# A change to a kernel

A Trainium2 kernel in Tile for eight cores. Each change is traced through the code before it is run; then its result is given, and at the end why.

## The inputs

From the reference program:

~~~python
D_MODEL = 1024
BATCH = 1
SEQ = 512
DEPTH = 1
SSM_EXPAND = 2
SSM_D_INNER = SSM_EXPAND * D_MODEL
SSM_HEAD_DIM = 64
SSM_N_HEADS = SSM_D_INNER // SSM_HEAD_DIM
SSM_N_GROUPS = 8
SSM_D_STATE = 128
SSM_CHUNK = 128
SSM_CONV_DIM = SSM_D_INNER + 2 * SSM_N_GROUPS * SSM_D_STATE
GDN_HEAD_K = 128
GDN_HEAD_V = 128
GDN_N_QK_HEADS = D_MODEL // GDN_HEAD_K
GDN_N_V_HEADS = 2 * GDN_N_QK_HEADS
GDN_KEY_DIM = GDN_N_QK_HEADS * GDN_HEAD_K
GDN_VAL_DIM = GDN_N_V_HEADS * GDN_HEAD_V
GDN_CHUNK = 64
GDN_CONV_DIM = 2 * GDN_KEY_DIM + GDN_VAL_DIM
CONV_K = 4
MLP_HIDDEN = 4 * D_MODEL
EPS = 1e-6
IN_SPLIT_SIZES = (SSM_D_INNER, SSM_CONV_DIM, SSM_N_HEADS, GDN_CONV_DIM, GDN_VAL_DIM,
                  GDN_N_V_HEADS, GDN_N_V_HEADS, D_MODEL, D_MODEL)
IN_PROJ_DIM = sum(IN_SPLIT_SIZES)
kernel_name = "hybrid_ssd_gdn_sandwich_adaln_block"
_first_inputs = setup_float32
_narrow_inputs = setup_float32
~~~

The reference program's inputs, by name, type and shape, before any split over the cores:

~~~text
x: bfloat16 [1, 512, 1024]
c: bfloat16 [1, 1024]
w_ada: bfloat16 [1, 1024, 6144]
b_ada: bfloat16 [1, 6144]
norm_mix_pre: bfloat16 [1, 1024]
norm_mix_post: bfloat16 [1, 1024]
w_in: bfloat16 [1, 1024, 14400]
ssm_conv_w: bfloat16 [1, 4, 4096]
ssm_conv_b: bfloat16 [1, 4096]
ssm_dt_bias: bfloat16 [1, 32]
ssm_A_log: bfloat16 [1, 32]
ssm_D: bfloat16 [1, 32]
ssm_norm_w: bfloat16 [1, 2048]
gdn_conv_w: bfloat16 [1, 4, 4096]
gdn_dt_bias: bfloat16 [1, 16]
gdn_A_log: bfloat16 [1, 16]
gdn_norm_w: bfloat16 [1, 128]
w_ssm_up: bfloat16 [1, 2048, 1024]
w_gdn_up: bfloat16 [1, 2048, 1024]
w_out: bfloat16 [1, 1024, 1024]
norm_mlp_pre: bfloat16 [1, 1024]
norm_mlp_post: bfloat16 [1, 1024]
w_mlp_up: bfloat16 [1, 1024, 4096]
w_mlp_down: bfloat16 [1, 4096, 1024]
~~~

## The kernel

This version passes the check below.

~~~python
import numpy as np
import ml_dtypes
import concourse.bass as bass
from concourse import mybir
BF = mybir.dt.bfloat16
F32 = mybir.dt.float32
U8 = mybir.dt.uint8
ACT = mybir.ActivationFunctionType
ALU = mybir.AluOpType
GROUPS = [list(range(8))]
EPS = 1e-6
S8 = ("core_a", "core_b", "hbm")
O_Z, O_X, O_B, O_C, O_DT = 0, 2048, 4096, 5120, 6144
O_Q, O_K, O_V, O_ZG, O_BG, O_AG, O_GS, O_GG = 6176, 7200, 8224, 10272, 12320, 12336, 12352, 13376
def input_shard_spec():
    return {
        "ssm_dt_bias": (None, S8), "ssm_A_log": (None, S8), "ssm_D": (None, S8),
        "gdn_dt_bias": (None, S8), "gdn_A_log": (None, S8), "ssm_norm_w": (None, S8),
        "w_mlp_up": (None, None, S8), "w_mlp_down": (None, S8, None),
    }
def _consts():
    i = np.arange(128)
    k, s = i[:, None], i[None, :]
    ident = (k == s)
    upper = (k <= s)
    lower = (k > s)
    ones = np.ones((128, 128))
    nstrict = -(k > s).astype(np.float32)
    em = np.zeros((128, 4, 2, 128))
    for r in range(8):
        for a in range(16):
            for t in range(4):
                for h in range(2):
                    em[r * 16 + a, t, h, h * 64 + t * 16 + a] = 1
    cb = np.concatenate([m.astype(np.float32) for m in (ident, upper, lower, ones, nstrict)] + [em.reshape(128, 1024)], 1)
    msk = np.zeros((128, 14, 128), np.uint8)
    for l in range(7):
        b = 1 << l
        m = ((k // b) % 2 == 1) & (s // b == k // b - 1)
        msk[:, 2 * l] = m
        msk[:, 2 * l + 1] = m.T
    pair = ((k % 64) == (s % 64)).astype(np.float32)
    half = np.zeros((128, 2, 128), np.float32)
    half[:, 0, :64] = 1
    half[:, 1, 64:] = 1
    cf = np.concatenate([ident.astype(np.float32), pair, half.reshape(128, 256)], 1).astype(np.float32)
    return cb.astype(ml_dtypes.bfloat16), msk.reshape(128, 14 * 128), cf
def kernel(tc, ins, outs):
    nc = tc.nc
    V, A, P, T = nc.vector, nc.scalar, nc.gpsimd, nc.tensor
    PW = nc.gpsimd
    out = outs[0]
    cb_np, msk_np, cf_np = _consts()
    cb_d = nc.inline_tensor(cb_np, name="cst_bf")
    mk_d = nc.inline_tensor(msk_np, name="cst_u8")
    cf_d = nc.inline_tensor(cf_np, name="cst_f32")
    pid = nc.sync.partition_id()
    pidg = nc.gpsimd.partition_id()
    with tc.sbuf_pool(name="ar", bufs=1) as AR, tc.sbuf_pool(name="w", bufs=1) as W, tc.sbuf_pool(name="sm", bufs=2) as SM, \
            tc.psum_pool(name="pa", bufs=3) as PA, tc.psum_pool(name="pb", bufs=3) as PB, tc.psum_pool(name="pc", bufs=2) as PC:
        S0 = 68 * 1024 + 256
        def at(off_kb, shape, dt, name):
            return AR.tile(shape, dt, name=name, offset=int(off_kb * 1024))
        def sat(off_kb, shape, dt, name):
            return AR.tile(shape, dt, name=name, offset=S0 + int(off_kb * 1024))
        def psa(dt=F32, n=512):
            return PA.tile([128, n], dt, name="psa", tag="psa")
        def psc(dt=F32, n=512):
            return PC.tile([128, n], dt, name="psc", tag="psc")
        def psb(dt=F32, n=512):
            return PB.tile([128, n], dt, name="psb", tag="psb")
        ctiny = W.tile([128, 8], F32, name="ctiny")
        V.memset(ctiny[:, 0:1], EPS)
        V.memset(ctiny[:, 1:2], 1.0)
        V.memset(ctiny[:, 2:6], -0.5)
        V.memset(ctiny[:, 6:7], EPS * EPS * 128)
        c_eps, c_one, c_mh, c_ee = ctiny[:, 0:1], ctiny[:, 1:2], ctiny[:, 2:6], ctiny[:, 6:7]
        xt = [at(12 + 2 * t, [128, 1024], BF, f"xt{t}") for t in range(4)]
        cT = W.tile([128, 8], BF, name="cT")
        wada = at(0, [128, 8, 3, 256], BF, "wada")
        bT = W.tile([128, 3, 2], BF, name="bT")
        mpre = W.tile([128, 8], BF, name="mpre")
        pida = nc.scalar.partition_id()
        def ada_load(j):
            nc.sync.dma_start(out=wada[:, :, j, :],
                              in_=ins["w_ada"][0][:, bass.ds(pid * 256 + j * 2048, 256)].rearrange("(k p) c -> p k c", p=128))
        def bada_load(j):
            nc.scalar.dma_start(out=bT[:, j, :], in_=ins["b_ada"][0, bass.ds(pida * 256 + j * 2048, 256)].rearrange("(h p) -> p h", p=128))
        nc.sync.dma_start(out=cT[:], in_=ins["c"][0].rearrange("(k p) -> p k", p=128))
        bada_load(0)
        cb = W.tile([128, cb_np.shape[1]], BF, name="cb")
        nc.scalar.dma_start(out=cb[:, 0:640], in_=cb_d[:, 0:640])
        nc.scalar.dma_start(out=mpre[:], in_=ins["norm_mix_pre"][0].rearrange("(k p) -> p k", p=128))
        A.preload_act_table_set("natural_log_exp_and_others")
        ada_load(0)
        for t in range(4):
            nc.sync.dma_start(out=xt[t][:], in_=ins["x"][0, t * 128:(t + 1) * 128, :])
        cf = W.tile([128, cf_np.shape[1]], F32, name="cf")
        ident, upper, lower, ones, nstrict = [cb[:, i * 128:(i + 1) * 128] for i in range(5)]
        em = cb[:, 640:1664].rearrange("p (i h m) -> p i h m", i=4, h=2)
        identf, pair = cf[:, 0:128], cf[:, 128:256]
        half = cf[:, 256:512].rearrange("p (h m) -> p h m", h=2)
        crow = W.tile([128, 128], BF, name="crow")
        rows = W.tile([128, 128], BF, name="rows")
        V.memset(crow[:], 0.0)
        P.memset(rows[:], 0.0)
        R_SCW, R_GCW, R_SCB = 0, 16, 32
        R_MPOST, R_LPRE, R_LPOST, R_SNW, R_GNW = 0, 8, 16, 24, 26
        scw, gcw = ins["ssm_conv_w"][0], ins["gdn_conv_w"][0]
        def two(src, n):
            return src.rearrange("t (b c) -> t b c", b=2)[:, :, bass.ds(pidg * n, n)]
        for r, n, src in (
                (R_GCW, 8, two(gcw[:, 0:2048], 128)),
                (R_GCW + 8, 8, gcw[:, bass.ds(pidg * 256 + 2048, 256)].rearrange("t (b c) -> t b c", b=2)),
                (R_SCW, 8, scw[:, bass.ds(pidg * 256, 256)].rearrange("t (b c) -> t b c", b=2)),
                (R_SCW + 8, 8, two(scw[:, 2048:4096], 128)),
                (R_SCB, 2, ins["ssm_conv_b"][0:1, bass.ds(pidg * 256, 256)].rearrange("o (a c) -> (o a) c", c=128)),
                (R_SCB + 2, 2, two(ins["ssm_conv_b"][0:1, 2048:4096], 128))):
            nc.gpsimd.dma_start(out=crow[r:r + n, :], in_=src)
        def conv_row(ti):
            return (R_SCW if ti < 4 else R_GCW) + ((ti % 4) // 2) * 8 + ti % 2
        vec = W.tile([128, 16], BF, name="vec")
        for off, n, nm in ((0, 2, "gdn_dt_bias"), (2, 4, "ssm_dt_bias"), (6, 2, "gdn_A_log"), (8, 4, "ssm_A_log")):
            nc.sync.dma_start(out=vec[:, off:off + n], in_=ins[nm][0:1, :].broadcast_to([128, n]))
        win = ins["w_in"][0]
        def wload(name, n, off, o):
            t = at(o, [128, 8, n], BF, name)
            nc.sync.dma_start(out=t[:], in_=win[:, bass.ds(pid * n + off, n)].rearrange("(k p) c -> p k c", p=128))
            return t
        wsm = at(20, [128, 8, 8], BF, "wsm")
        for o, n, off in ((0, 2, O_AG), (2, 4, O_DT), (6, 2, O_BG)):
            nc.sync.dma_start(out=wsm[:, :, o:o + n], in_=win[:, bass.ds(pid * n + off, n)].rearrange("(k p) c -> p k c", p=128))
        wk = wload("wk", 128, O_K, 20.25)
        wq = wload("wq", 128, O_Q, 22.25)
        wv = wload("wv", 256, O_V, 24.25)
        mk = W.tile([128, 14, 128], U8, name="mk")
        nc.sync.dma_start(out=mk[:], in_=mk_d[:, :].rearrange("p (a b) -> p a b", a=14))
        wB = wload("wB", 128, O_B, 28.25)
        wC = wload("wC", 128, O_C, 30.25)
        wx = wload("wx", 256, O_X, 32.25)
        nc.sync.dma_start(out=vec[:, 12:16], in_=ins["ssm_D"][0:1, :].broadcast_to([128, 4]))
        wz = wload("wz", 256, O_Z, 48)
        wzg = wload("wzg", 256, O_ZG, 52)
        ada_load(1)
        ada_load(2)
        wgs = wload("wgs", 128, O_GS, 56)
        wgg = wload("wgg", 128, O_GG, 58)
        nc.sync.dma_start(out=cb[:, 640:1664], in_=cb_d[:, 640:1664])
        nc.sync.dma_start(out=cf[:], in_=cf_d[:, :])
        xo = sat(22, [64, 1024], BF, "xo")
        nc.sync.dma_start(out=xo[:], in_=ins["x"][0, bass.ds(pid * 64, 64), :])
        for r, n, src in (
                (R_GNW, 1, ins["gdn_norm_w"][0:1, :]),
                (R_SNW, 2, ins["ssm_norm_w"][0].rearrange("(a c) -> a c", c=128)),
                (R_MPOST, 8, ins["norm_mix_post"][0].rearrange("(a c) -> a c", c=128)),
                (R_LPRE, 8, ins["norm_mlp_pre"][0].rearrange("(a c) -> a c", c=128)),
                (R_LPOST, 8, ins["norm_mlp_post"][0].rearrange("(a c) -> a c", c=128))):
            nc.sync.dma_start(out=rows[r:r + n, :], in_=src)
        wguB = W.tile([128, 8, 1024], BF, name="wguB")
        wguA = at(0, [128, 8, 1024], BF, "wguA")
        def wgu_load(t, q):
            for hf in range(2):
                nc.sync.dma_start(out=t[:, hf * 4:hf * 4 + 4, :], in_=ins["w_gdn_up"][0, q * 1024 + hf * 512:q * 1024 + hf * 512 + 512, :].rearrange("(k p) c -> p k c", p=128))
        wgu_load(wguB, 1)
        wguk = [wguA[:, k, :] for k in range(8)] + [wguB[:, k, :] for k in range(8)]
        def exchange(dst, src, stream=None, **kw):
            with tc.collective(replica_groups=GROUPS, shared_outs=[dst], sems=1, stream=stream) as cc:
                (recv,) = cc.sems
                inc = cc.remote_dma_broadcast_einops(dst, src, remote_sem=recv, **kw)
                cc.wait_inc(recv, inc, acquire=[dst])
        with tc.manual_schedule(engines={mybir.EngineType.PE, mybir.EngineType.Activation, mybir.EngineType.DVE, mybir.EngineType.Pool}):
            cs = SM.tile([128, 8], F32, name="cs")
            A.activation(cs[:], cT[:], ACT.Exp, scale=-1.0)
            V.tensor_scalar_add(cs[:], cs[:], 1.0)
            V.reciprocal(cs[:], cs[:])
            cact = SM.tile([128, 8], BF, name="cact")
            V.tensor_mul(cact[:], cs[:], cT[:])
            def mod_part(j0, n, name):
                ps = psb(F32, 8)
                for j in range(j0, j0 + n):
                    for hf in range(2):
                        c_ = (j - j0) * 2 + hf
                        for k in range(8):
                            T.matmul(ps[:, c_:c_ + 1], wada[:, k, j, hf * 128:hf * 128 + 128], cact[:, k:k + 1], start=k == 0, stop=k == 7)
                loc = W.tile([128, 2 * n], F32, name=name + "l")
                V.tensor_add(loc[:], ps[:, 0:2 * n], bT[:, j0:j0 + n, :].rearrange("p j h -> p (j h)"))
                full = W.tile([128, 8, 2 * n], F32, name=name)
                exchange(full[:], loc[:], repeat="R p f -> S p R f")
                return full
            hT = at(60, [128, 8, 512], BF, "hT")
            tps = [(psa if k < 2 else psc)(BF, 1024) for k in range(4)]
            xss = [SM.tile([128, 1], F32, name=f"ss{t}") for t in range(4)]
            xrs = [SM.tile([128, 1], F32, name=f"rs{t}") for t in range(4)]
            def x_sq(t):
                junk = sat(6 + 2 * t, [128, 1024], BF, f"junk{t}")
                if t % 2 == 0:
                    A.activation(junk[:], xt[t][:], ACT.Square, scale=1.0 / 32, accum_out=xss[t][:])
                else:
                    V.scalar_tensor_tensor(junk[:], xt[t][:], 1.0 / 1024, xt[t][:], ALU.mult, ALU.mult, accum_out=xss[t][:])
                P.tensor_scalar(xss[t][:], xss[t][:], EPS, 0.0, ALU.add, ALU.add)
                P.tensor_tensor(xrs[t][:], xss[t][:], c_mh[:, 0:1], ALU.pow)
            def x_tr(t):
                xn = sat(2 + 2 * (t % 2), [128, 1024], BF, f"xn{t}")
                V.tensor_scalar_mul(xn[:], xt[t][:], xrs[t][:])
                for k in range(8):
                    T.transpose(tps[k // 2][:, (k % 2) * 512 + t * 128:(k % 2) * 512 + t * 128 + 128], xn[:, k * 128:(k + 1) * 128], ident)
            modA = mod_part(0, 1, "modA")
            hps = psb()
            def heat(n):
                for _ in range(n):
                    T.matmul(hps[:], ident, cb[:, 0:512], start=True, stop=True)
            heat(8)
            x_sq(0)
            x_sq(1)
            x_sq(2)
            x_tr(0)
            x_sq(3)
            x_tr(1)
            x_tr(2)
            x_tr(3)
            heat(3)
            def bc(ap, n):
                return ap.unsqueeze(1).broadcast_to([128, n, ap.shape[-1]])
            eA = SM.tile([128, 6], F32, name="eA")
            A.activation(eA[:], vec[:, 6:12], ACT.Exp)
            sh1 = W.tile([128, 8], F32, name="sh1")
            S1 = W.tile([128, 8], F32, name="S1")
            V.scalar_tensor_tensor(S1[:], modA[:, 4:8, :].rearrange("p r h -> p (r h)"), 1.0, mpre[:], ALU.add, ALU.mult)
            V.tensor_copy(sh1[:], modA[:, 0:4, :].rearrange("p r h -> p (r h)"))
            def evict(k, act):
                src = tps[k // 2][:, (k % 2) * 512:(k % 2) * 512 + 512]
                if act:
                    A.activation(hT[:, k, :], src, ACT.Identity, bias=sh1[:, k:k + 1], scale=S1[:, k:k + 1])
                else:
                    V.tensor_scalar(hT[:, k, :], src, S1[:, k:k + 1], sh1[:, k:k + 1], ALU.mult, ALU.add)
            for k in (0, 1, 4):
                evict(k, True)
            for k in (2, 3, 6, 7, 5):
                evict(k, False)
            cr_ps = psb(BF, 128)
            T.transpose(cr_ps[:], crow[:], ident)
            cprm = W.tile([128, 128], BF, name="cprm")
            V.tensor_copy(cprm[:], cr_ps[:])
            cpb = W.tile([128, 4], F32, name="cpb")
            V.tensor_copy(cpb[:], cr_ps[:, R_SCB:R_SCB + 4])
            dg = at(36.25, [128, 8, 4, 128], BF, "dg")
            def mk_dg(ti, eng):
                r = conv_row(ti)
                cw = cprm[:, r:r + 8].rearrange("p (j b) -> p j b", b=2)[:, :, 0:1].broadcast_to([128, 4, 128])
                eng.tensor_tensor(dg[:, ti], bc(ident, 4), cw, ALU.mult)
            mk_dg(5, V)
            mk_dg(4, V)
            TT = sat(14, [128, 4, 2, 128], BF, "TT")
            RR = sat(16, [128, 4, 2, 128], BF, "RR")
            for g in range(2):
                V.tensor_copy(TT[:, 2 * g:2 * g + 2].rearrange("p c h l -> p (c h) l"), bc(ident, 4))
                V.tensor_copy(RR[:, 2 * g:2 * g + 2].rearrange("p c h l -> p (c h) l"), bc(ident, 4))
            def proj(wt, off):
                ps = psa()
                for i, k in enumerate((0, 2, 3, 1, 6, 7, 4, 5)):
                    T.matmul(ps[:], wt[:, k, off:off + 128], hT[:, k, :], start=i == 0, stop=i == 7)
                return ps
            coff = {"kT": 18, "qT": 19, "vT0": 20, "vT1": 21, "kn": 22, "qn": 23, "BT": 28, "CT": 29, "xT0": 30, "xT1": 31}
            def conv_in(ps, ti):
                ci = SM.tile([128, 516], BF, name="ci", bufs=3)
                V.memset(ci[:, 0:4], 0.0)
                if ti >= 4:
                    V.tensor_copy(ci[:, 4:516], ps[:])
                else:
                    A.copy(ci[:, 4:516], ps[:])
                return ci
            def conv_mm(ci, ti, name):
                p2 = psa()
                for j in range(4):
                    T.matmul(p2[:], dg[:, ti, j, :], ci[:, j + 1:j + 513], start=j == 0, stop=j == 3)
                return p2
            def conv_out(p2, ti, name):
                o = sat(coff[name], [128, 512], BF, name)
                if ti < 4:
                    A.activation(o[:], p2[:], ACT.Silu, bias=cpb[:, ti:ti + 1])
                else:
                    A.activation(o[:], p2[:], ACT.Silu)
                return o
            def conv(wt, off, ti, name):
                return conv_out(conv_mm(conv_in(proj(wt, off), ti), ti, name), ti, name)
            pk = proj(wk, 0)
            sps = psb()
            for c in range(4):
                for k in range(8):
                    T.matmul(sps[:, c * 8:c * 8 + 8], hT[:, k, c * 128:(c + 1) * 128], wsm[:, k, :], start=k == 0, stop=k == 7)
            pq = proj(wq, 0)
            sv = sps[:, 0:32].rearrange("p (c e) -> p c e", e=8)
            raw = SM.tile([128, 4, 6], F32, name="raw")
            V.tensor_tensor(raw[:], sv[:, :, 0:6], bc(vec[:, 0:6], 4), ALU.add)
            ax = SM.tile([128, 4, 6], F32, name="ax")
            V.scalar_tensor_tensor(ax[:], raw[:], -1.0, raw[:], ALU.mult, ALU.max)
            A.activation(ax[:], ax[:], ACT.Exp, scale=-1.0)
            A.activation(ax[:], ax[:], ACT.Ln, bias=c_one)
            sp = W.tile([128, 4, 6], F32, name="sp")
            V.scalar_tensor_tensor(sp[:], raw[:], 0.0, ax[:], ALU.max, ALU.add)
            av = W.tile([128, 4, 6], F32, name="av")
            V.scalar_tensor_tensor(av[:], sp[:], -1.0, bc(eA[:], 4), ALU.mult, ALU.mult)
            beta = W.tile([128, 4, 2], F32, name="beta")
            A.activation(beta[:], sv[:, :, 6:8], ACT.Exp, scale=-1.0)
            V.tensor_scalar_add(beta[:], beta[:], 1.0)
            V.reciprocal(beta[:], beta[:])
            avb = W.tile([128, 24], BF, name="avb")
            V.tensor_copy(avb[:, 0:8].rearrange("p (c h) -> p c h", h=2), av[:, :, 0:2])
            V.tensor_copy(avb[:, 8:24].rearrange("p (c h) -> p c h", h=4), av[:, :, 2:6])
            wps = psb()
            T.matmul(wps[:, 0:24], lower, avb[:], start=True, stop=True)
            T.matmul(wps[:, 24:48], upper, avb[:], start=True, stop=True)
            wsE = W.tile([128, 48], F32, name="wsE")
            A.activation(wsE[:], wps[:, 0:48], ACT.Exp)
            wsG, wsS = wsE[:, 0:8].rearrange("p (c h) -> p c h", h=2), wsE[:, 8:24].rearrange("p (c h) -> p c h", h=4)
            ecG = wsE[:, 24:32].rearrange("p (c h) -> p c h", h=2)
            ck = conv_in(pk, 5)
            DTg = sat(40, [128, 4, 2, 128], BF, "DTg")
            EBg = sat(42, [128, 4, 2, 128], BF, "EBg")
            DTs = sat(44, [128, 4, 4, 128], BF, "DTs")
            EBs = sat(48, [128, 4, 4, 128], BF, "EBs")
            DN = sat(0, [128, 4, 2, 128], BF, "DN")
            def masked(eng, t, mask, lo):
                eng.tensor_tensor(t[:], bc(mask, 8), avb[:, lo:lo + 8].unsqueeze(2).broadcast_to([128, 8, 128]), ALU.mult)
                return t
            def decay(dst, st, src, q, pool=psb):
                d = pool()
                T.matmul(d[:], st, src[:, q * 4:q * 4 + 4, :].rearrange("p a l -> p (a l)"), start=True, stop=True)
                A.activation(dst, d[:], ACT.Exp)
            fl = lambda t, c, n: t[:, c:c + n].rearrange("p c h l -> p (c h l)")
            aU = masked(V, sat(32, [128, 8, 128], BF, "aU"), upper, 0)
            aL = masked(P, sat(34, [128, 8, 128], BF, "aL"), lower, 0)
            mk_dg(6, P)
            mk_dg(7, P)
            p2k = conv_mm(ck, 5, "kT")
            cq = conv_in(pq, 4)
            p2q = conv_mm(cq, 4, "qT")
            pv0 = proj(wv, 0)
            kT = conv_out(p2k, 5, "kT")
            qT = conv_out(p2q, 4, "qT")
            def tok_sumsq(src, name):
                sq = SM.tile([128, 512], BF, name="sq")
                V.tensor_mul(sq[:], src[:], src[:])
                ps = psb(F32, 4)
                for c in range(4):
                    T.matmul(ps[:, c:c + 1], sq[:, c * 128:(c + 1) * 128], ones[:, 0:1], start=True, stop=True)
                o = W.tile([128, 4], F32, name=name)
                V.tensor_scalar_add(o[:], ps[:], EPS)
                return o
            ksq = tok_sumsq(kT, "ksq")
            rk2 = W.tile([128, 4], F32, name="rk2")
            V.reciprocal(rk2[:], ksq[:])
            rk1 = W.tile([128, 4], F32, name="rk1")
            P.tensor_tensor(rk1[:], ksq[:], c_mh, ALU.pow)
            def e2(ap):
                return ap.unsqueeze(2).broadcast_to([128, 4, 2])
            bk2 = W.tile([128, 4, 2], F32, name="bk2")
            V.tensor_tensor(bk2[:], beta[:], e2(rk2[:]), ALU.mult)
            NA = sat(2, [128, 4, 2, 128], BF, "NA")
            AT = sat(4, [128, 4, 2, 128], BF, "AT")
            QE = sat(6, [128, 4, 2, 128], BF, "QE")
            VB = sat(8, [128, 4, 2, 128], BF, "VB")
            KBE = sat(10, [128, 4, 2, 128], BF, "KBE")
            KD = sat(12, [128, 4, 2, 128], BF, "KD")
            def b2(ap, n=2):
                return ap.unsqueeze(1).broadcast_to([128, n, 128])
            def dmm(st, src, q, pool):
                d = pool()
                T.matmul(d[:], st, src[:, q * 4:q * 4 + 4, :].rearrange("p a l -> p (a l)"), start=True, stop=True)
                return d
            dN = [dmm(upper, aL, q, psb) for q in range(2)]
            for q in range(2):
                A.activation(fl(DN, 2 * q, 2), dN[q][:], ACT.Exp)
            kk = psc()
            for c in range(4):
                T.matmul(kk[:, c * 128:(c + 1) * 128], kT[:, c * 128:(c + 1) * 128], kT[:, c * 128:(c + 1) * 128], start=True, stop=True)
            kkm = SM.tile([128, 4, 128], BF, name="kkm", bufs=1)
            V.tensor_tensor(kkm[:], kk[:].rearrange("p (c l) -> p c l", c=4), bc(nstrict, 4), ALU.mult)
            for c in range(4):
                for h in range(2):
                    V.scalar_tensor_tensor(NA[:, c, h, :], DN[:, c, h, :], bk2[:, c, h:h + 1], kkm[:, c, :], ALU.mult, ALU.mult)
            qk = psc()
            for c in range(4):
                T.matmul(qk[:, c * 128:(c + 1) * 128], kT[:, c * 128:(c + 1) * 128], qT[:, c * 128:(c + 1) * 128], start=True, stop=True)
            for q in range(2):
                decay(fl(DTg, 2 * q, 2), lower, aU, q)
            for q in range(2):
                decay(fl(EBg, 2 * q, 2), ones, aU, q)
            qkm = sat(36, [128, 4, 128], BF, "qkm")
            V.tensor_tensor(qkm[:], qk[:].rearrange("p (c l) -> p c l", c=4), bc(upper, 4), ALU.mult)
            be2 = W.tile([128, 4, 2], F32, name="be2")
            P.tensor_tensor(be2[:], bk2[:], ecG, ALU.mult)
            bv = W.tile([128, 4, 2], F32, name="bv")
            P.tensor_tensor(bv[:], beta[:], e2(rk1[:]), ALU.mult)
            Dc = W.tile([128, 2], F32, name="Dc")
            for i in range(2):
                for hh in range(2):
                    P.tensor_copy(Dc[hh * 64:hh * 64 + 64, i:i + 1], vec[hh * 64:hh * 64 + 64, 12 + 2 * i + hh:13 + 2 * i + hh])
        aUs = [masked(P, sat(28 + 2 * i, [128, 8, 128], BF, f"aUs{i}"), upper, 8 + 8 * i) for i in range(2)]
        for ti in (2, 3, 0, 1):
            mk_dg(ti, P)
        for j in (1, 2):
            bada_load(j)
        modB = mod_part(1, 2, "modB")
        wgu_load(wguA, 0)
        wup = W.tile([128, 8, 512], BF, name="wup")
        nc.sync.dma_start(out=wup[:], in_=ins["w_mlp_up"][0].rearrange("(k p) c -> p k c", p=128))
        prob = lambda t, g: t[:, 2 * g:2 * g + 2].rearrange("p c h l -> p (c h) l")
        for l in range(7):
            for g in range(2):
                n_, t_, r_ = prob(NA, g), prob(TT, g), prob(RR, g)
                p1 = psb()
                p1v = p1[:].rearrange("p (a l) -> p a l", a=4)
                if l == 0:
                    V.copy_predicated(t_, b2(mk[:, 0, :], 4), n_)
                    for q in range(4):
                        T.matmul(p1v[:, q, :], n_[:, q, :], ident, start=True, stop=True)
                    V.copy_predicated(r_, b2(mk[:, 1, :], 4), p1v)
                    continue
                for q in range(4):
                    T.matmul(p1v[:, q, :], n_[:, q, :], r_[:, q, :], start=True, stop=True)
                pp = SM.tile([128, 4, 128], BF, name="pp")
                A.activation(pp[:], p1v, ACT.Copy)
                p2 = psb()
                p2v = p2[:].rearrange("p (a l) -> p a l", a=4)
                for q in range(4):
                    T.matmul(p2v[:, q, :], t_[:, q, :], pp[:, q, :], start=True, stop=True)
                if l < 6:
                    p3 = psb()
                    p3v = p3[:].rearrange("p (a l) -> p a l", a=4)
                    for q in range(4):
                        T.matmul(p3v[:, q, :], pp[:, q, :], t_[:, q, :], start=True, stop=True)
                V.copy_predicated(r_, b2(mk[:, 2 * l + 1, :], 4), p2v)
                if l < 6:
                    V.copy_predicated(t_, b2(mk[:, 2 * l, :], 4), p3v)
        qsq = tok_sumsq(qT, "qsq")
        V.tensor_scalar_mul(qsq[:], qsq[:], EPS * 128)
        with tc.manual_schedule(engines={mybir.EngineType.Activation}):
            for c in range(4):
                decay(fl(DTs, c, 1), lower, aUs[c // 2], c % 2, psc)
                decay(fl(EBs, c, 1), ones, aUs[c // 2], c % 2, psc)
            pv1 = proj(wv, 128)
            vT = [conv_out(conv_mm(conv_in(pv0, 6), 6, "vT0"), 6, "vT0")]
            vT.append(conv_out(conv_mm(conv_in(pv1, 7), 7, "vT1"), 7, "vT1"))
        for c in range(4):
            sl = slice(c * 128, (c + 1) * 128)
            V.tensor_tensor(AT[:, c], DTg[:, c], b2(qkm[:, c, :]), ALU.mult)
            tp = psc(BF, 384)
            T.transpose(tp[:, 0:128], kT[:, sl], ident)
            T.transpose(tp[:, 128:256], vT[0][:, sl], ident)
            T.transpose(tp[:, 256:384], vT[1][:, sl], ident)
            for h in range(2):
                if c > 0:
                    A.activation(KBE[:, c, h, :], tp[:, 0:128], ACT.Copy, scale=be2[:, c, h:h + 1])
                if c < 3:
                    A.activation(KD[:, c, h, :], tp[:, 0:128], ACT.Copy, scale=wsG[:, c, h:h + 1])
                A.activation(VB[:, c, h, :], tp[:, 128 + h * 128:256 + h * 128], ACT.Copy, scale=bv[:, c, h:h + 1])
        for c in range(1, 4):
            P.tensor_tensor(QE[:, c], EBg[:, c], b2(qT[:, c * 128:(c + 1) * 128]), ALU.mult)
        ST = [[W.tile([128, 128], BF, name=f"ST{h}_{i}") for i in range(2)] for h in range(2)]
        oT = [sat(24 + h, [128, 512], BF, f"oT{h}") for h in range(2)]
        for c in range(4):
            for h in range(2):
                if c > 0:
                    wp = psb(F32, 128)
                    T.matmul(wp[:], KBE[:, c, h, :], RR[:, c, h, :], start=True, stop=True)
                    wT = SM.tile([128, 128], BF, name="wT")
                    A.mul(wT[:], wp[:], -1.0)
                vp = psb(F32, 128)
                T.matmul(vp[:], RR[:, c, h, :], VB[:, c, h, :], start=True, stop=c == 0)
                if c > 0:
                    T.matmul(vp[:], wT[:], ST[h][c % 2][:], start=False, stop=True)
                vn = SM.tile([128, 128], BF, name="vn")
                V.tensor_copy(vn[:], vp[:])
                op = psb(F32, 128)
                if c > 0:
                    T.matmul(op[:], ST[h][c % 2][:], QE[:, c, h, :], start=True, stop=False)
                T.matmul(op[:], vn[:], AT[:, c, h, :], start=c == 0, stop=True)
                A.copy(oT[h][:, c * 128:(c + 1) * 128], op[:])
                if c < 3:
                    sp_ = psb(F32, 128)
                    T.matmul(sp_[:], KD[:, c, h, :], vn[:], start=True, stop=True)
                    nxt = ST[h][(c + 1) % 2]
                    if c == 0:
                        V.tensor_copy(nxt[:], sp_[:])
                    else:
                        V.scalar_tensor_tensor(nxt[:], ST[h][c % 2][:], EBg[:, c, h, 127:128], sp_[:], ALU.mult, ALU.add)
        pr_ps = psb(BF, 128)
        T.transpose(pr_ps[:], rows[:], ident)
        prm = W.tile([128, 128], F32, name="prm")
        V.tensor_copy(prm[:], pr_ps[:])
        BT = conv(wB, 0, 2, "BT")
        CT = conv(wC, 0, 3, "CT")
        xT = [conv(wx, 128 * i, i, f"xT{i}") for i in range(2)]
        Sst = [W.tile([128, 4, 64], BF, name=f"Sst{i}") for i in range(2)]
        ecl = W.tile([128, 4, 4, 1], BF, name="ecl")
        P.tensor_copy(ecl[:], EBs[:, :, :, 127:128])
        xds, xws, Bss = [], [], []
        for c in range(4):
            sl = slice(c * 128, (c + 1) * 128)
            cps = psc(F32, 128)
            T.matmul(cps[:], BT[:, sl], CT[:, sl], start=True, stop=True)
            cbm = SM.tile([128, 128], BF, name="cbm")
            V.tensor_mul(cbm[:], cps[:], upper)
            V.tensor_tensor(DTs[:, c], DTs[:, c], b2(cbm[:], 4), ALU.mult)
            if c > 0:
                P.tensor_tensor(EBs[:, c], EBs[:, c], b2(CT[:, sl], 4), ALU.mult)
        for c in range(4):
            sl = slice(c * 128, (c + 1) * 128)
            tp = psc(BF, 384)
            T.transpose(tp[:, 0:128], xT[0][:, sl], ident)
            T.transpose(tp[:, 128:256], xT[1][:, sl], ident)
            T.transpose(tp[:, 256:384], BT[:, sl], ident)
            xd = SM.tile([128, 4, 64], BF, name="xd", bufs=4)
            V.tensor_tensor(xd[:], tp[:, 0:256].rearrange("p (h q) -> p h q", h=4),
                            sp[:, c, 2:6].unsqueeze(2).broadcast_to([128, 4, 64]), ALU.mult)
            xds.append(xd)
            if c < 3:
                xw = SM.tile([128, 4, 64], BF, name="xw", bufs=3)
                V.tensor_tensor(xw[:], xd[:], wsS[:, c, :].unsqueeze(2).broadcast_to([128, 4, 64]), ALU.mult)
                xws.append(xw)
                Bs = SM.tile([128, 128], BF, name="Bs", bufs=3)
                A.copy(Bs[:], tp[:, 256:384])
                Bss.append(Bs)
        def ssd_chunk(c):
            sl = slice(c * 128, (c + 1) * 128)
            if c < 3:
                sps_ = psb(F32, 256)
                T.matmul(sps_[:], Bss[c][:], xws[c][:].rearrange("p h q -> p (h q)"), start=True, stop=True)
                nxt = Sst[(c + 1) % 2]
                pv = sps_[:].rearrange("p (h q) -> p h q", h=4)
                if c == 0:
                    A.copy(nxt[:], pv)
                else:
                    V.tensor_tensor(nxt[:], Sst[c % 2][:], ecl[:, c].broadcast_to([128, 4, 64]), ALU.mult)
                    V.tensor_tensor(nxt[:], nxt[:], pv, ALU.add)
            yp2 = psc(F32, 256)
            for i in range(2):
                yp = yp2[:, i * 128:i * 128 + 128]
                T.matmul(yp, dD[:, i, :], xT[i][:, sl], start=True, stop=False)
                for hh in range(2):
                    h = 2 * i + hh
                    o = yp[hh * 64:hh * 64 + 64, :]
                    T.matmul(o, xds[c][:, h, :], DTs[:, c, h, :], start=False, stop=c == 0)
                    if c > 0:
                        T.matmul(o, Sst[c % 2][:, h, :], EBs[:, c, h, :], start=False, stop=True)
            V.tensor_tensor(yz[:, :, sl], yp2[:].rearrange("p (i l) -> p i l", i=2), zs[:, :, sl], ALU.mult)
        def silu_proj(wt, dst):
            for i in range(2):
                ps = proj(wt, 128 * i)
                A.activation(dst[:, i, :], ps[:], ACT.Silu)
        ygs = W.tile([128, 8, 2, 64], BF, name="ygs")
        ygd = W.tile([128, 8, 2, 64], BF, name="ygd")
        gts = W.tile([128, 8, 2, 64], BF, name="gts")
        gdst = W.tile([128, 8, 2, 64], BF, name="gdst")
        fl3 = lambda t: t[:].rearrange("p r a t -> p r (a t)")
        v8 = lambda ap: ap.rearrange("p (s t) -> p s t", s=8)
        zs = sat(32, [128, 2, 512], BF, "zs")
        silu_proj(wz, zs)
        yz = sat(36, [128, 2, 512], BF, "yz")
        dD = SM.tile([128, 2, 128], BF, name="xw", bufs=3)
        for i in range(2):
            P.tensor_scalar(dD[:, i, :], ident, Dc[:, i:i + 1], 0.0, ALU.mult, ALU.add)
        for c in range(4):
            ssd_chunk(c)
        def rstd_bcast(ps, scale, extra):
            t = SM.tile([128, 4], F32, name="nt")
            if extra is None:
                V.tensor_scalar(t[:], ps[:], scale, EPS, ALU.mult, ALU.add)
            else:
                V.scalar_tensor_tensor(t[:], ps[:], scale, extra, ALU.mult, ALU.add)
            P.tensor_tensor(t[:], t[:], c_mh, ALU.pow)
            rb = psb()
            for c in range(4):
                dd = SM.tile([128, 128], BF, name="dd")
                if extra is None or c >= 2:
                    V.tensor_scalar_mul(dd[:], ident, t[:, c:c + 1])
                else:
                    A.mul(dd[:], ident, t[:, c:c + 1])
                T.matmul(rb[:, c * 128:(c + 1) * 128], ones, dd[:], start=True, stop=True)
            return rb
        sqs = sat(38, [128, 2, 512], BF, "sqs")
        V.tensor_mul(sqs[:], yz[:], yz[:])
        ps = psb(F32, 4)
        for c in range(4):
            for i in range(2):
                T.matmul(ps[:, c:c + 1], sqs[:, i, c * 128:(c + 1) * 128], ones[:, 0:1], start=i == 0, stop=i == 1)
        rb = rstd_bcast(ps, 1.0 / 256, None)
        yss = W.tile([128, 8, 2, 64], BF, name="yss")
        ysd = W.tile([128, 8, 2, 64], BF, name="ysd")
        for i in range(2):
            V.scalar_tensor_tensor(yss[:, :, i, :], v8(yz[:, i, :]), prm[:, R_SNW + i:R_SNW + i + 1], v8(rb[:]), ALU.mult, ALU.mult)
        exchange(fl3(ysd), fl3(yss), stream="s", rearrange="R p S f -> S p R f")
        zg = sat(26, [128, 2, 512], BF, "zg")
        silu_proj(wzg, zg)
        zws, gsq = [], []
        for h in range(2):
            zw = SM.tile([128, 512], BF, name="zw")
            V.tensor_scalar_mul(zw[:], zg[:, h, :], prm[:, R_GNW:R_GNW + 1])
            V.tensor_mul(zw[:], zw[:], oT[h][:])
            zws.append(zw)
            sq = SM.tile([128, 512], BF, name="sq")
            V.tensor_mul(sq[:], oT[h][:], oT[h][:])
            gsq.append(sq)
        for h in range(2):
            ps = psb(F32, 4)
            for c in range(4):
                T.matmul(ps[:, c:c + 1], gsq[h][:, c * 128:(c + 1) * 128], ones[:, 0:1], start=True, stop=True)
            rb = rstd_bcast(ps, 1.0 / 128, qsq[:])
            V.tensor_tensor(ygs[:, :, h, :], v8(zws[h][:]), v8(rb[:]), ALU.mult)
        exchange(fl3(ygd), fl3(ygs), stream="g", rearrange="R p S f -> S p R f")
        with tc.manual_schedule(engines={mybir.EngineType.Activation}):
            for i, w_ in enumerate((wgs, wgg)):
                ps = proj(w_, 0)
                th = sat(44 + i, [128, 512], BF, f"th{i}")
                A.activation(th[:], ps[:], ACT.Tanh, scale=0.5)
                V.tensor_scalar(gts[:, :, i, :], th[:].rearrange("p (s t) -> p s t", s=8), 0.5, 0.5, ALU.mult, ALU.add)
            A.preload_act_table_set("natural_log_exp_and_others")
        exchange(fl3(gdst), fl3(gts), stream="t", rearrange="R p S f -> S p R f")
        wsuq = [at(16 + 8 * q, [128, 4, 1024], BF, f"wsu{q}") for q in range(4)]
        wo = sat(0, [128, 8, 1024], BF, "wo")
        for hf in range(2):
            nc.sync.dma_start(out=wo[:, hf * 4:hf * 4 + 4, :], in_=ins["w_out"][0, hf * 512:hf * 512 + 512, :].rearrange("(k p) c -> p k c", p=128))
        def wsu_load(q):
            nc.sync.dma_start(out=wsuq[q][:], in_=ins["w_ssm_up"][0, q * 512:(q + 1) * 512, :].rearrange("(k p) c -> p k c", p=128))
        wsuk = [wsuq[k // 4][:, k % 4, :] for k in range(16)]
        wsu_load(0)
        wsu_load(1)
        wsu_load(2)
        wsu_load(3)
        v42 = lambda ap: ap.rearrange("p (r h) -> p r h", h=2)
        G1 = W.tile([128, 8], F32, name="G1")
        V.tensor_tensor(v42(G1[:]), modB[:, 0:4, 0:2], v42(prm[:, R_MPOST:R_MPOST + 8]), ALU.mult)
        sh2 = W.tile([128, 8], F32, name="sh2")
        V.tensor_copy(v42(sh2[:]), modB[:, 4:8, 0:2])
        S2 = W.tile([128, 8], F32, name="S2")
        V.scalar_tensor_tensor(v42(S2[:]), modB[:, 0:4, 2:4], 1.0, v42(prm[:, R_LPRE:R_LPRE + 8]), ALU.add, ALU.mult)
        xoT = W.tile([128, 8, 64], F32, name="xoT")
        xp = psa(BF, 512)
        for k in range(8):
            T.transpose(xp[:, k * 64:(k + 1) * 64], xo[:, k * 128:(k + 1) * 128], ident[0:64, 0:64])
        A.copy(xoT[:].rearrange("p k t -> p (k t)"), xp[:])
        def up_half(wt, src, q):
            ps = psa(F32, 256)
            for d in range(4):
                for k in range(16):
                    T.matmul(ps[:, d * 64:(d + 1) * 64], wt[k][:, (4 * q + d) * 128:(4 * q + d + 1) * 128], src[:, k // 2, k % 2, :], start=k == 0, stop=k == 15)
            return ps[:].rearrange("p (d t) -> p d t", d=4)
        mg = at(64, [128, 8, 64], F32, "mg")
        ms = at(66, [128, 8, 64], F32, "ms")
        mT = W.tile([128, 8, 64], BF, name="mT")
        qs = [slice(4 * q, 4 * q + 4) for q in range(2)]
        for q in range(2):
            V.tensor_tensor(ms[:, qs[q]], up_half(wsuk, ysd, q), gdst[:, qs[q], 0, :], ALU.mult)
        for q in range(2):
            V.tensor_tensor(mg[:, qs[q]], up_half(wguk, ygd, q), gdst[:, qs[q], 1, :], ALU.mult)
            V.tensor_add(mT[:, qs[q]], mg[:, qs[q]], ms[:, qs[q]])
        opv = []
        for q in range(2):
            ps = psa(F32, 256)
            for d in range(4):
                for k in range(8):
                    T.matmul(ps[:, d * 64:(d + 1) * 64], wo[:, k, (4 * q + d) * 128:(4 * q + d + 1) * 128], mT[:, k, :], start=k == 0, stop=k == 7)
            opv.append(ps[:].rearrange("p (d t) -> p d t", d=4))
        wdn = at(16, [128, 4, 1024], BF, "wdn")
        nc.sync.dma_start(out=wdn[:], in_=ins["w_mlp_down"][0].rearrange("(k p) c -> p k c", p=128))
        b64 = lambda ap: ap.unsqueeze(2).broadcast_to([128, 4, 64])
        bt4 = lambda ap: ap.unsqueeze(1).broadcast_to([128, 4, 64])
        def rms64(sqv, dt, name):
            ps = psb(F32, 64)
            for k in range(8):
                T.matmul(ps[:], ones, sqv[:, k, :], start=k == 0, stop=k == 7)
            A.activation(ps[:], ps[:], ACT.Ln, bias=c_eps, scale=1.0 / 1024)
            r = SM.tile([128, 64], dt, name=name)
            A.activation(r[:], ps[:], ACT.Exp, scale=-0.5)
            return r
        sq1 = SM.tile([128, 8, 64], BF, name="sq1")
        og = SM.tile([128, 8, 64], F32, name="og", bufs=1)
        for q in range(2):
            A.activation(sq1[:, qs[q]], opv[q], ACT.Square)
            V.tensor_tensor(og[:, qs[q]], opv[q], b64(G1[:, qs[q]]), ALU.mult)
        r1 = rms64(sq1, F32, "r1")
        x1 = W.tile([128, 8, 64], F32, name="x1")
        sq2 = SM.tile([128, 8, 64], BF, name="sq1")
        for q in range(2):
            V.tensor_tensor(og[:, qs[q]], og[:, qs[q]], bt4(r1[:]), ALU.mult)
            V.tensor_add(x1[:, qs[q]], og[:, qs[q]], xoT[:, qs[q]])
            A.activation(sq2[:, qs[q]], x1[:, qs[q]], ACT.Square)
        xs2 = SM.tile([128, 8, 64], F32, name="og", bufs=1)
        for q in range(2):
            V.tensor_tensor(xs2[:, qs[q]], x1[:, qs[q]], b64(S2[:, qs[q]]), ALU.mult)
        r2 = rms64(sq2, F32, "r1")
        h2 = W.tile([128, 8, 64], BF, name="h2")
        h2a = [sat(16 + 4 * q, [128, 8, 4, 64], BF, f"h2a{q}") for q in range(2)]
        for q in range(2):
            ks = slice(4 * q, 4 * q + 4)
            V.tensor_tensor(xs2[:, ks], xs2[:, ks], r2[:].unsqueeze(1).broadcast_to([128, 4, 64]), ALU.mult)
            V.tensor_tensor(h2[:, ks], xs2[:, ks], sh2[:, ks].unsqueeze(2).broadcast_to([128, 4, 64]), ALU.add)
            exchange(h2a[q][:].rearrange("p r k t -> p r (k t)"), h2[:, ks].rearrange("p k t -> p (k t)"), stream="gs"[q], repeat="R p f -> S p R f")
        G2 = W.tile([128, 8], F32, name="G2")
        V.tensor_tensor(v42(G2[:]), modB[:, 4:8, 2:4], v42(prm[:, R_LPOST:R_LPOST + 8]), ALU.mult)
        dgk = sat(40, [128, 8, 128], F32, "dgk")
        P.tensor_tensor(dgk[:], bc(identf, 8), G2[:].unsqueeze(2).broadcast_to([128, 8, 128]), ALU.mult)
        g2p = psa()
        for k in range(4):
            for hh in range(2):
                T.matmul(g2p[:, k * 128:(k + 1) * 128], half[:, hh, :], dgk[:, hh * 4 + k, :], start=hh == 0, stop=hh == 1)
        g2r = W.tile([128, 512], F32, name="g2r")
        A.copy(g2r[:], g2p[:])
        hps = psb()
        for _ in range(4):
            T.matmul(hps[:], h2[:, 0:2, :].rearrange("p k t -> p (k t)"), wdn[:, 0, 0:512], start=True, stop=True)
        hid = [sat(48 + m, [128, 512], BF, f"hid{m}") for m in range(4)]
        ups = [psa(), psa(), psa(), psb()]
        for q in range(2):
            for m in range(4):
                for k in range(4):
                    T.matmul(ups[m][:], wup[:, 4 * q + k, m * 128:(m + 1) * 128], h2a[q][:, :, k, :], start=q + k == 0, stop=q + k == 4)
        for m in range(4):
            ps = ups[m]
            rl = SM.tile([128, 512], BF, name="sq")
            A.activation(rl[:].rearrange("p (i s a) -> p s i a", i=4, s=8), ps[:].rearrange("p (s i a) -> p s i a", s=8, i=4), ACT.Relu)
            V.tensor_mul(hid[m][:], rl[:], rl[:])
        x1p = psb()
        for k in range(4):
            for hh in range(2):
                T.matmul(x1p[hh * 64:hh * 64 + 64, k * 128:(k + 1) * 128], x1[:, hh * 4 + k, :], identf, start=True, stop=True)
        x1r = W.tile([128, 512], F32, name="x1r")
        A.copy(x1r[:], x1p[:])
        dsrc = sat(24, [128, 4, 1024], BF, "dsrc")
        ddst = [sat(32 + 4 * q, [128, 2, 1024], BF, f"ddst{q}") for q in range(2)]
        fp = psb()
        for i in range(4):
            for n in range(2):
                ps = psa()
                for m in range(4):
                    lt = hid[m][:, i * 128:(i + 1) * 128]
                    T.matmul(ps[:], lt, wdn[:, m, n * 512:(n + 1) * 512], start=m == 0, stop=m == 3)
                if n == 0:
                    A.copy(dsrc[:, i, 0:512], ps[:])
                else:
                    V.tensor_copy(dsrc[:, i, 512:1024], ps[:])
            if i % 2:
                exchange(ddst[i // 2][:].rearrange("p i d -> p (i d)"), dsrc[:, i - 1:i + 1, :].rearrange("p i d -> p (i d)"), stream="gs"[i // 2], rearrange="R (S a) f -> S (R a) f")
        hp2 = psb()
        for _ in range(9):
            T.matmul(hp2[:], dsrc[:, 3, 896:1024], wdn[:, 0, 0:512], start=True, stop=True)
        for i in range(4):
            for hh in range(2):
                T.matmul(fp[:], em[:, i, hh, :], ddst[i // 2][:, i % 2, hh * 512:(hh + 1) * 512], start=i + hh == 0, stop=i + hh == 4)
        junk2 = SM.tile([128, 512], BF, name="sq")
        fs = SM.tile([128, 1], F32, name="fs")
        A.activation(junk2[:], fp[:], ACT.Square, accum_out=fs[:])
        fg = SM.tile([128, 8, 64], F32, name="og", bufs=1)[:].rearrange("p a b -> p (a b)")
        V.tensor_tensor(fg, fp[:], g2r[:], ALU.mult)
        f2 = psb(F32, 1)
        T.matmul(f2[:], pair, fs[:], start=True, stop=True)
        fr = SM.tile([128, 1], F32, name="fr")
        A.activation(fr[:], f2[:], ACT.Ln, bias=c_eps, scale=1.0 / 1024)
        A.activation(fr[:], fr[:], ACT.Exp, scale=-0.5)
        fo = W.tile([128, 512], BF, name="fo")
        fa = [sat(40 + 4 * q, [128, 8, 256], BF, f"fa{q}") for q in range(2)]
        ov = out[0].rearrange("(r t) (h f) -> h t r f", r=8, h=2)
        for q in range(2):
            cs_ = slice(256 * q, 256 * q + 256)
            V.scalar_tensor_tensor(fo[:, cs_], fg[:, cs_], fr[:], x1r[:, cs_], ALU.mult, ALU.add)
            exchange(fa[q][:], fo[:, cs_], stream="gs"[q], repeat="R p f -> S p R f")
        for q in range(2):
            cs_ = slice(256 * q, 256 * q + 256)
            nc.sync.dma_start(out=ov[0][:, :, cs_], in_=fa[q][0:64])
            nc.scalar.dma_start(out=ov[1][:, :, cs_], in_=fa[q][64:128])
~~~

## The check

Each version is built for the chip and then run in the instruction-level simulator with its race detector on. The run must end, and the outputs must be finite and agree with the reference within bounds. A version can fail by a data race, a semaphore race, a deadlock, NaN or inf, wrong values, a read of memory that it has not written, or a refusal by the build. The simulator fills memory that was never written with NaN and refuses most reads of bytes that still belong to an earlier tile. Tile gives a tile its slot at its first write; tiles of one tag take their slots in the order in which the code first writes them, while other ready work may be reordered; a deadlock over slots is found when the kernel is built.

## Change 1, to the kernel above

~~~diff
--- before.py
+++ after.py
@@ -241,6 +241,8 @@
             T.transpose(cr_ps[:], crow[:], ident)
             cprm = W.tile([128, 128], BF, name="cprm")
             V.tensor_copy(cprm[:], cr_ps[:])
+            cpf = W.tile([128, 32], F32, name="cpf")
+            V.tensor_copy(cpf[:], cr_ps[:, 0:32])
             cpb = W.tile([128, 4], F32, name="cpb")
             V.tensor_copy(cpb[:], cr_ps[:, R_SCB:R_SCB + 4])
             dg = at(36.25, [128, 8, 4, 128], BF, "dg")
@@ -397,7 +399,7 @@
                 for hh in range(2):
                     P.tensor_copy(Dc[hh * 64:hh * 64 + 64, i:i + 1], vec[hh * 64:hh * 64 + 64, 12 + 2 * i + hh:13 + 2 * i + hh])
         aUs = [masked(P, sat(28 + 2 * i, [128, 8, 128], BF, f"aUs{i}"), upper, 8 + 8 * i) for i in range(2)]
-        for ti in (2, 3, 0, 1):
+        for ti in (2, 3):
             mk_dg(ti, P)
         for j in (1, 2):
             bada_load(j)
@@ -489,9 +491,17 @@
         T.transpose(pr_ps[:], rows[:], ident)
         prm = W.tile([128, 128], F32, name="prm")
         V.tensor_copy(prm[:], pr_ps[:])
+        def conv_pool(wt, off, ti, name):
+            ci = conv_in(proj(wt, off), ti)
+            acc = sat(24 + 2 * ti, [128, 512], F32, f"pacc{ti}")
+            r = conv_row(ti)
+            P.tensor_scalar(acc[:], ci[:, 1:513], cpf[:, r:r + 1], 0.0, ALU.mult, ALU.add)
+            for j in range(1, 4):
+                P.scalar_tensor_tensor(acc[:], ci[:, j + 1:j + 513], cpf[:, r + 2 * j:r + 2 * j + 1], acc[:], ALU.mult, ALU.add)
+            return conv_out(acc, ti, name)
         BT = conv(wB, 0, 2, "BT")
         CT = conv(wC, 0, 3, "CT")
-        xT = [conv(wx, 128 * i, i, f"xT{i}") for i in range(2)]
+        xT = [conv_pool(wx, 128 * i, i, f"xT{i}") for i in range(2)]
         Sst = [W.tile([128, 4, 64], BF, name=f"Sst{i}") for i in range(2)]
         ecl = W.tile([128, 4, 4, 1], BF, name="ecl")
         P.tensor_copy(ecl[:], EBs[:, :, :, 127:128])
~~~

### Trace

1. The hunks in order.
 - Hunk 1 adds `cpf` (pool W, [128, 32] F32, 128 bytes per partition) and a DVE copy from `cr_ps[:, 0:32]` in a psb bank.
 - Hunk 2 drops `mk_dg(0, P)` and `mk_dg(1, P)`, so `dg[:, 0]` and `dg[:, 1]` are no longer written.
 - Hunk 3 defines `conv_pool`: `proj` into psa, `conv_in` into tag `ci`, then a Pool chain into `pacc{ti}` at `sat(24 + 2 * ti)`, then `conv_out`. The two `xT` tiles now come from it.

2. Hunk 1. `T.transpose(cr_ps[:], crow[:], ident)` writes all 128 columns of `cr_ps` before the copy, which sits between two existing DVE reads of the same bank. It is a BF read from PSUM into an F32 SBUF tile, on an engine that may read PSUM. Pool later reads `cpf` in SBUF, so no Pool operand lies in PSUM. W grows by 128 bytes, which is small.

3. Hunk 2. Are the unwritten parts of `dg` still read? `dg[:, ti, j, :]` is read only in `conv_mm`. After the change its calls have ti = 5, 4, 6, 7, 2 and 3, and all six are still built. `conv_pool` never touches `dg`. The removed blocks had no other consumer. This closes.

4. Weights. For ti=0, `conv_row` gives 0 + 0 + 0 = 0; for ti=1 it gives 1. The old diagonal took `cprm[:, r:r + 8]` viewed as (j b) with b=0, that is column r + 2j. The new code reads r for j=0 and `r + 2 * j` for j = 1, 2, 3: columns 0, 2, 4, 6 for ti=0 and 1, 3, 5, 7 for ti=1, all below 32. These match.

5. Window. The old matmul for tap j reads `ci[:, j + 1:j + 513]`. The new j=0 slice is 1:513 and the last is 4:516. Columns 0:4 come from the memset and 4:516 from `A.copy`, so every byte is written. A bf16 start at column 1 is 2-byte aligned, which suffices. Sums are in F32 with the same bf16 weights, so the values agree closely. `conv_out` adds `cpb` and applies Silu as before; ScalarE may read F32 from SBUF.

6. Pool instructions. `P.tensor_scalar` with a [128, 1] scalar and a second op already has the shape of `P.tensor_scalar(dD[:, i, :], ident, Dc[:, i:i + 1], 0.0, ...)`. `P.scalar_tensor_tensor` is new on Pool; the kernel had it only on DVE. Its operands are `ci`, a `cpf` column and `acc`, all in SBUF with 512 elements and the same partitions. The Trainium skill on GPSIMD rules out PSUM operands and calls two-input elementwise work slow; it does not say whether this opcode is refused. That stays a residual build risk. The in-place `acc` reads and writes the same element in the same core's 16 partitions, and Tile tracks the chain.

7. Addresses. `pacc0` covers sat 24 to 26 KiB and `pacc1` covers 26 to 28 KiB, each 512 × 4 = 2048 bytes. `oT[0]` is at 24 to 25 and `oT[1]` at 25 to 26. `zg` is at 26 to 28. `BT`, `CT`, `xT0` and `xT1` start at 28, so they are clear. Question: `oT` is written in the GDN loop and read later by `V.tensor_mul(zw[:], zw[:], oT[h][:])` and the `gsq` multiply, both after `conv_pool` in the code. Does `pacc0` destroy it?

8. Tile holds a tile's bytes until its release, which depends on all accessors. So `pacc0` and `oT` cannot both own the range: whichever is first written later waits. The remaining question is whether that wait closes a cycle.

9. Case a: `pacc0` is written first, while the GDN chain runs. It needs `hT`, `wx`, psa, `ci` and `cpf`; its release needs `xT0` at 30, freed once the `aUs` decays have read. None of these needs `oT` or a psb slot. `oT` then waits briefly. No cycle.

10. Case b: `oT` is written first. `pacc0` waits for the `zw` and `gsq` multiplies. Those need `zg`, `prm` and `oT`. `zg` needs `proj(wzg)` through psa and the range 26 to 28.
 - psa order is: xT0 proj, xT1 proj, two for `zs`, two for `zg`. Each xT psa is freed by its copy into `ci`, not by `pacc`. The `zs` ones are freed by Silu into sat 32, where `aU` is finished.
 - `ci` has 3 slots: BT, CT and xT0; xT1 takes BT's, free after `conv_mm`. xT0 can hold its own.
 - `pacc1` either precedes `zg`, and its chain ends at `xT1` without needing `pacc0`, or follows it and waits for the `zw` multiplies.
 - `gsq` uses tag `sq`, whose earlier users are the two `tok_sumsq` tiles; `zw` has two free slots.
 So `oT` can be released before `pacc0` exists, and no dependency runs back.

11. Does issue order force a cycle? The outer `manual_schedule` block ends before `aUs`, and the later ones cover only Activation around the decays and around `th`. The `zg` Silu lies outside both and precedes the `th` block. DVE and Pool are free here, and ready work may be reordered past the blocked Pool chain. The `yss` exchange does need `xT0` and precedes `zg` in the code, but `zg` does not read its result. The printed lines show no fence there, though a schedule that kept strict code order would stop.

12. Races. Pool, ACT and DVE accesses to `pacc`, `ci` and `xT` go through tracked tiles, and no hand-placed semaphore changes. No PSUM tag gains an allocation; `conv_pool` takes one psa fewer per call.

13. Forecast. Values, coverage and space hold. The riskiest new access is `pacc0` over the live `oT` bytes. It is closed by release-on-last-accessor together with the acyclic path from `zg` to the `zw` multiplies. Remaining doubts are a scheduler deadlock over that range and a build refusal of `P.scalar_tensor_tensor`. A pass is slightly more likely than any single failure.

Verdict before the run: it passes the check (chance of passing: 50 in 100).

### Result

The version was refused by the build.

~~~text
ValueError: I-1092: Engine Pool is invalid for TensorScalarPtr instruction. Must be DVE. A scalar_tensor_tensor runs only on the Vector engine (DVE), and the compiler refuses the program. Use nc.vector.scalar_tensor_tensor
~~~

## Trying a fix

Step 6 left this as its build risk: I-1092 refuses Pool for TensorScalarPtr, which is the new `P.scalar_tensor_tensor` in `conv_pool`, its only use on Pool. A repair must multiply and add on Pool separately, using instructions the kernel already runs there, with a second buffer for the product.

~~~diff
--- before.py
+++ after.py
@@ -494,9 +494,11 @@
         def conv_pool(wt, off, ti, name):
             ci = conv_in(proj(wt, off), ti)
-            acc = sat(24 + 2 * ti, [128, 512], F32, f"pacc{ti}")
+            acc = sat(26 * ti, [128, 512], F32, f"pacc{ti}")
+            prd = sat(38, [128, 512], F32, f"pprd{ti}")
             r = conv_row(ti)
             P.tensor_scalar(acc[:], ci[:, 1:513], cpf[:, r:r + 1], 0.0, ALU.mult, ALU.add)
             for j in range(1, 4):
-                P.scalar_tensor_tensor(acc[:], ci[:, j + 1:j + 513], cpf[:, r + 2 * j:r + 2 * j + 1], acc[:], ALU.mult, ALU.add)
+                P.tensor_scalar(prd[:], ci[:, j + 1:j + 513], cpf[:, r + 2 * j:r + 2 * j + 1], 0.0, ALU.mult, ALU.add)
+                P.tensor_tensor(acc[:], acc[:], prd[:], ALU.add)
             return conv_out(acc, ti, name)
         BT = conv(wB, 0, 2, "BT")
~~~

Both replacement instructions already run on Pool, `P.tensor_tensor` there with mult and pow. The products use sat 38 to 40 KiB, unused until `sqs`. Offset tiles keep program order, so `pacc0` at 24 would wait for the last reads of `oT`; it moves to 0 to 2, after `DN` and before `wo`. `pacc1` stays at 26, before `zg`. No total grows. Remaining risks are a hidden slot cycle and the space for `cpf`; both look small. Chance of passing: 86 in 100.

The patched version passed the check.

The run confirms that the split into `P.tensor_scalar` and `P.tensor_tensor` builds and passes; the patched version was not run on a chip. The patch cures the fault. It gives up the fused step: each of the three later taps is now two Pool instructions through `prd`, which both channel tiles share in turn. Moving `pacc0` was not tested alone, so its need is not proven; other free bytes could also hold it. Nor must a repair split the step on Pool, as the try says: the message itself names `nc.vector.scalar_tensor_tensor`, which would keep the fused step and move it to DVE; that was not run.

## Why change 1 failed

The build ties an operation to the engines that accept it, and `scalar_tensor_tensor` is accepted on DVE alone. Operands, values, addresses and semaphores play no part. Before the change, every such call in the kernel was on `V`, and Pool was given only forms that it takes. The call stands in a loop of three taps for each of two channel tiles, six calls in all, and all share the fault.

On a chip. The build refuses this version, so no program exists and nothing reaches a chip.

The trace in hindsight. Step 6 met the right line but left it as a residual risk, and step 13 still forecast a pass. It tested memory and partitions, and found nothing that shows the opcode to be available on Pool. The printed code gave a strong hint: Pool's compute instructions there are only `tensor_scalar`, `tensor_tensor`, `tensor_copy` and `memset`. That was a hint, not proof.

Steps 7 to 11, on `pacc0` over `oT`, stay not run, since the build stopped first. Step 8 leaves open which of the two is written first, but Tile keeps the first writes of overlapping offset tiles in program order. So `oT` comes first, case a of step 9 cannot arise, and only case b of step 10 can. By the same rule `pacc1` is written before `zg`, so the alternative in step 10 that `pacc1` follows `zg` cannot arise either. The patched version no longer has that overlap: its `pacc0` reuses the bytes of `DN`, and `wo` later takes them.

To carry over. When a change moves a computation to another engine, check for each instruction that this engine accepts that very operation, not only its operands. A `scalar_tensor_tensor` given to Pool is refused by the build.
